# A change to a kernel

A Trainium2 kernel in Tile. Each change is traced through the code before it is run; then its result is given, and at the end why.

## The inputs

From the reference program:

~~~python
D_MODEL = 1024
BATCH = 1
SEQ = 256
DEPTH = 4
N_MIXERS = 3
N_CONV_LAYERS = (DEPTH + 2) // 3
N_POOL_LAYERS = (DEPTH + 1) // 3
N_ATTN_LAYERS = DEPTH // 3
CONV_WIDTH = 3
POOL_WINDOWS = (2, 4, 8, 16)
N_POOL_GROUPS = len(POOL_WINDOWS)
POOL_GROUP_CH = D_MODEL // N_POOL_GROUPS
HEAD_DIM = 128
N_HEADS = D_MODEL // (2 * HEAD_DIM)
Q_BLOCK = 128
NUM_BUCKETS = 32
MAX_DISTANCE = 128
D_FF = ((8 * D_MODEL // 3 + 255) // 256) * 256
EPS = 1e-6
kernel_name = "hybrid_conv_pool_diffattn_encoder"
_drawn_inputs = setup_inputs
def setup_inputs(seed: int = 0) -> dict:
    key = jax.random.key(seed)
    ks = jax.random.split(key, 18)
    n = jax.random.normal
    f32 = jnp.float32
    sd = D_MODEL ** -0.5
    return {
        "x": n(ks[0], (BATCH, SEQ, D_MODEL), f32),
        "norm_g": 1.0 + 0.1 * n(ks[1], (DEPTH, 4, D_MODEL), f32),
        "conv_w_in": sd * n(ks[2], (N_CONV_LAYERS, D_MODEL, 3 * D_MODEL), f32),
        "conv_w": (CONV_WIDTH ** -0.5) * n(ks[3], (N_CONV_LAYERS, CONV_WIDTH, D_MODEL), f32),
        "conv_w_out": sd * n(ks[4], (N_CONV_LAYERS, D_MODEL, D_MODEL), f32),
        "pool_w": (POOL_GROUP_CH ** -0.5) * n(ks[5], (N_POOL_LAYERS, N_POOL_GROUPS, POOL_GROUP_CH, POOL_GROUP_CH), f32),
        "pool_scale": 1.0 + 0.1 * n(ks[6], (N_POOL_LAYERS, D_MODEL), f32),
        "attn_w_qkv": sd * n(ks[7], (N_ATTN_LAYERS, D_MODEL, 3 * D_MODEL), f32),
        "attn_w_o": sd * n(ks[8], (N_ATTN_LAYERS, D_MODEL, D_MODEL), f32),
        "lambda_q1": 0.1 * n(ks[9], (N_ATTN_LAYERS, HEAD_DIM), f32),
        "lambda_k1": 0.1 * n(ks[10], (N_ATTN_LAYERS, HEAD_DIM), f32),
        "lambda_q2": 0.1 * n(ks[11], (N_ATTN_LAYERS, HEAD_DIM), f32),
        "lambda_k2": 0.1 * n(ks[12], (N_ATTN_LAYERS, HEAD_DIM), f32),
        "attn_subln_g": 1.0 + 0.1 * n(ks[13], (N_ATTN_LAYERS, 2 * HEAD_DIM), f32),
        "rel_bias": 0.5 * n(ks[14], (NUM_BUCKETS, N_HEADS), f32),
        "ffn_w_gate": sd * n(ks[15], (DEPTH, D_MODEL, D_FF), f32),
        "ffn_w_up": sd * n(ks[16], (DEPTH, D_MODEL, D_FF), f32),
        "ffn_w_down": (D_FF ** -0.5) * n(ks[17], (DEPTH, D_FF, D_MODEL), f32),
    }
def setup_inputs(seed=0):
    import zlib
    import numpy as np
    out = dict(_drawn_inputs(seed))
    spreads = {}
    factors = {'lambda_q1': 3.224}
    for name, (base, spread) in spreads.items():
        noise = np.random.default_rng([zlib.crc32(name.encode()), seed]).standard_normal(out[name].shape)
        drawn = base * np.exp(spread * noise) if base else spread * noise
        out[name] = __import__('jax').numpy.asarray(drawn.astype(out[name].dtype))
    for name, factor in factors.items():
        out[name] = (out[name] * factor).astype(out[name].dtype)
    return out
~~~

## The kernel

This version passes the check below. Parts that the changes do not touch are left out, as marked.

~~~python
from contextlib import ExitStack
import numpy as np
import concourse.bass as bass
import concourse.tile as tile
from concourse import mybir
from concourse.masks import make_identity
F32 = mybir.dt.float32
F32R = mybir.dt.float32r
BF16 = mybir.dt.bfloat16
I32 = mybir.dt.int32
AF = mybir.ActivationFunctionType
ALU = mybir.AluOpType
AX = mybir.AxisListType
P = 128
D = 1024
S = 256
DFF = 2816
NS = DFF // 256
NH = 4
HD = 128
EPS = 1e-6
WINDOWS = (2, 4, 8, 16)
BUCKET_STARTS = (0, 1, 2, 3, 4, 5, 6, 7, 8, 12, 16, 23, 32, 46, 64, 91)
LAMBDA_INIT = 0.8 - 0.6 * float(np.exp(-0.3 * 2))
RS_MAGIC = 1597463007.0
RS_C = -0.5 * 0.375 * (9.0 / 64.0)
NP = 12
NR = 3
class Pinned:
    def __init__(self, tc, eng):
        self._tc, self._eng = tc, eng
    def __getattr__(self, name):
        f = getattr(self._eng, name)
        def call(*a, **k):
            r = f(*a, **k)
            self._tc.keep_in_program_order(r)
            return r
        return call
class Weights:
    def __init__(self, kb, n):
        self.kb, self.n = kb, n
        self.loaded = self.prepped = self.released = 0
        self.raw, self.split, self.uses = {}, {}, {}
        self.fold = {}
    def load(self):
        if self.loaded >= self.n:
            return
        kb, i = self.kb, self.loaded
        t = kb.wraw.tile([P, 2048], F32, tag="raw", name=f"raw{i}")
        cuts = (0, 512, 1024, 2048) if i == 0 else (0, 2048)
        for a, b in zip(cuts, cuts[1:]):
            kb.SP.dma_start(out=t[:, a:b], in_=kb.w[i][:, a:b])
        self.raw[i] = t
        self.loaded += 1
    def prep(self):
        kb, (i, c) = self.kb, divmod(self.prepped, 2)
        while self.loaded <= i:
            self.load()
        raw = self.raw[i][:, c * 1024 : (c + 1) * 1024]
        if i in self.fold:
            self.fold[i](raw, c)
        hi = kb.wsp.tile([P, 1024], F32R, tag="hi", name=f"hi{i}_{c}")
        lo = kb.wsp.tile([P, 1024], F32R, tag="lo", name=f"lo{i}_{c}")
        n = 512 if i == 0 else 1024
        for a in range(0, 1024, n):
            sl = slice(a, a + n)
            kb.A.copy(hi[:, sl], raw[:, sl])
            kb.V.tensor_tensor(lo[:, sl], raw[:, sl], hi[:, sl].bitcast(F32), op=ALU.subtract)
        self.split[i, c] = (hi, lo)
        self.uses[i, c] = 0
        self.prepped += 1
        if c == 1:
            del self.raw[i]
            while self.loaded < min(self.n, i + 1 + NR):
                self.load()
    def get(self, i, c):
        while self.prepped <= 2 * i + c:
            self.prep()
        return self.split[i, c]
    def used(self, i, c, times=2):
        self.uses[i, c] += 1
        if self.uses[i, c] == times:
            self.released += 1
            del self.split[i, c]
    def pump(self, k):
        for _ in range(k):
            if self.prepped < 2 * self.n and self.prepped - self.released < NP:
                self.prep()
class Kernel:
    def __init__(self, ctx, tc, x, w, gains, taps, pscale, lam, subg, rel, onehot, band, gcol, out):
        self.tc, self.nc = tc, tc.nc
        nc = self.nc
        self.V, self.A, self.T = Pinned(tc, nc.vector), Pinned(tc, nc.scalar), Pinned(tc, nc.tensor)
        self.G, self.SP = Pinned(tc, nc.gpsimd), Pinned(tc, nc.sync)
        self.w, self.gains, self.taps, self.out = w, gains, taps, out
        self.pscale, self.lamv, self.subg, self.rel = pscale, lam, subg, rel
        self.onehot, self.band = onehot, band
        pool = lambda name, bufs=1, **k: ctx.enter_context(tc.tile_pool(name=name, bufs=bufs, **k))
        self.c = pool("c")
        self.wraw = pool("wraw", NR)
        self.wsp = pool("wsp", NP)
        self.gp = pool("gp", 1)
        self.st = pool("st", 12)
        ps = bass.MemoryType.PSUM
        self.ps_acc = pool("ps_acc", 4, space=ps)
# ... lines 106 to 108 left out
        self.wi = 0
        self.W = Weights(self, w.shape[0])
        self.x = self.c.tile([P, 2, D], F32, name="x")
        xv = x.rearrange("(t p) d -> p t d", p=P)
        self.gc = self.c.tile([P, 2, 8], F32, name="gc")
        self.A.dma_start(out=self.gc, in_=gcol)
# ... lines 115 to 118 left out
        self.ident = self.c.tile([P, P], F32, name="ident")
        make_identity(nc, self.ident)
        self.xh = [self.c.tile([P, 8, P], F32R, name=f"xh{t}") for t in range(2)]
        self.xl = [self.c.tile([P, 8, P], F32R, name=f"xl{t}") for t in range(2)]
        self.r2 = [self.c.tile([P, 1], F32, name=f"rstd{t}") for t in range(2)]
        self.xg, self.s2 = [None, None], [None, None]
    def stat(self):
        return self.st.tile([P, 8], F32, tag="st", name="st")
    def pump(self):
        self.W.pump(3)
    def junk(self):
        return self.gp.tile([P, 512], BF16, tag="junk", name="junk")
    def take(self, n):
        i = self.wi
        self.wi += n
        return list(range(i, i + n))
    def acc(self):
        return self.ps_acc.tile([P, 512], F32, tag="acc", name="acc")
    def mm(self):
        return self.ps_mm.tile([P, 512], F32, tag="mm", name="mm")
    def tr(self):
        return self.ps_tr.tile([P, 512], F32, tag="tr", name="tr")
    def gain(self, row, kind):
        g = self.gp.tile([P, D], F32, tag=kind, name=kind)
        self.G.dma_start(out=g, in_=self.gains[row].partition_broadcast(P))
        return g
    def rsqrt(self, s, a, b):
        return self.rsqrts([s], a, b)[0]
    def rsqrts(self, ss, a, b):
        V = self.V
        q = [(s, s[:, 2:3], s[:, 3:4], s[:, 4:5]) for s in ss]
        for s, v, y, t in q:
            if b is None:
                V.tensor_scalar(v, s[:, a : a + 1], EPS, None, op0=ALU.add)
            else:
                V.tensor_scalar(v, s[:, a : a + 1], s[:, b : b + 1], EPS, op0=ALU.add, op1=ALU.add)
        for s, v, y, t in q:
            V.tensor_scalar(y.bitcast(I32), v.bitcast(I32), -0.5, RS_MAGIC, op0=ALU.mult, op1=ALU.add)
        for s, v, y, t in q:
            V.scalar_tensor_tensor(t, y, v, y, op0=ALU.mult, op1=ALU.mult)
        for s, v, y, t in q:
            V.scalar_tensor_tensor(t, t, -10.0 / 3.0, t, op0=ALU.add, op1=ALU.mult)
        for s, v, y, t in q:
            V.scalar_tensor_tensor(y, t, 5.0, y, op0=ALU.add, op1=ALU.mult)
        for s, v, y, t in q:
            V.scalar_tensor_tensor(t, y, v, y, op0=ALU.mult, op1=ALU.mult)
        for s, v, y, t in q:
            V.scalar_tensor_tensor(y, t, -64.0 / 3.0, y, op0=ALU.add, op1=ALU.mult)
        return [x[2] for x in q]
    def split(self, src, hi, lo, act=True):
        if act:
            self.A.copy(hi, src)
        else:
            self.V.tensor_copy(hi, src)
        self.V.tensor_tensor(lo, src, hi.bitcast(F32), op=ALU.subtract)
    def proj(self, t, slab, bank, k0=0, k1=8):
        T = self.T
        for k in range(k0, k1):
            i, c = slab[k // 4], k % 4 // 2
            hi, lo = self.W.get(i, c)
            sl = slice((k % 2) * 512, (k % 2 + 1) * 512)
            xh, xl = self.xh[t][:, k, :], self.xl[t][:, k, :]
            T.matmul(bank, xh, hi[:, sl], start=k == 0, stop=False)
            T.matmul(bank, xh, lo[:, sl], start=False, stop=False)
            T.matmul(bank, xl, hi[:, sl], start=False, stop=k == 7)
            if k % 2:
                self.W.used(i, c)
    def down(self, t, wid, zh, zl, accs, first, last, n_outer=False):
        T = self.T
        order = []
        for c in range(2):
            hi, lo = self.W.get(wid, c)
            order += [(c, zh, hi, 0), (c, zh, hi, 1), (c, zh, lo, 0), (c, zh, lo, 1), (c, zl, hi, 0), (c, zl, hi, 1)]
        if n_outer:
            order.sort(key=lambda o: o[3])
        left = [6, 6]
        for c, z, wt, n in order:
            left[n] -= 1
            T.matmul(
                accs[n],
                z[c],
                wt[:, n * 512 : (n + 1) * 512],
                start=first and left[n] == 5,
                stop=last and left[n] == 0,
            )
        for c in range(2):
            self.W.used(wid, c)
    def transposes(self, bank, srcs):
        for i, s in enumerate(srcs):
            self.T.transpose(bank[:, i * P : (i + 1) * P], s, self.ident)
    def warm(self, b, n):
        for _ in range(n):
            self.T.matmul(b[:, 0:P], self.ident, self.ident, start=True, stop=True)
    def first_transposed(self, t, pump=0):
        banks = [self.acc() for _ in range(4)]
        part = [banks[k % 4][:, (k // 4) * P : (k // 4 + 1) * P] for k in range(8)]
        for k in range(8):
            self.T.transpose(part[k], self.x[:, t, k * P : (k + 1) * P], self.ident)
        for k in range(8):
            xh, g = self.xh[t][:, k, :], self.gc[:, k : k + 1]
            self.A.activation(xh, part[k], AF.Copy, scale=g)
            self.V.scalar_tensor_tensor(
                self.xl[t][:, k, :], part[k], g, xh.bitcast(F32), op0=ALU.mult, op1=ALU.subtract
            )
            if k in (1, 3):
                self.W.pump(pump)
    def first_rstd(self, t):
        s = self.stat()
        self.s2[t] = s
        for h in range(2):
            self.A.activation(
                self.junk(), self.x[:, t, h * 512 : (h + 1) * 512], AF.Square, scale=1.0 / 32,
                accum_out=s[:, h : h + 1],
            )
        self.x_rstd(t)
    def boundary(self, t, m, g_post, g_pre, nxt, rstd=None):
        V, A = self.V, self.A
        s = self.stat()
        mg = self.gp.tile([P, D], F32, tag="mg", name="mg")
        for h in range(2):
            A.activation(self.junk(), m[h], AF.Square, scale=1.0 / 32, accum_out=s[:, h : h + 1])
        H = [slice(0, 512), slice(512, 1024)]
        V.scalar_tensor_tensor(mg[:, H[0]], m[0], RS_C, g_post[:, H[0]], op0=ALU.mult, op1=ALU.mult)
        if rstd is None:
            y = self.rsqrt(s, 0, 1)
        else:
            y, yx = self.rsqrts([s, self.s2[rstd]], 0, 1)
        x = self.x[:, t, :]
        V.scalar_tensor_tensor(x[:, H[0]], mg[:, H[0]], y, x[:, H[0]], op0=ALU.mult, op1=ALU.add)
        if rstd is not None:
            V.tensor_scalar(self.r2[rstd], yx, RS_C, None, op0=ALU.mult)
        V.scalar_tensor_tensor(mg[:, H[1]], m[1], RS_C, g_post[:, H[1]], op0=ALU.mult, op1=ALU.mult)
        if nxt is None:
            ov = self.out.rearrange("(t p) d -> p t d", p=P)
            A.dma_start(out=ov[:, t, H[0]], in_=x[:, H[0]])
            for a in (512, 768):
                sl = slice(a, a + 256)
                V.scalar_tensor_tensor(x[:, sl], mg[:, sl], y, x[:, sl], op0=ALU.mult, op1=ALU.add)
                self.SP.dma_start(out=ov[:, t, sl], in_=x[:, sl])
            return
        V.scalar_tensor_tensor(x[:, H[1]], mg[:, H[1]], y, x[:, H[1]], op0=ALU.mult, op1=ALU.add)
        s2 = self.stat()
        self.s2[t] = s2
        for h in range(2):
            A.activation(self.junk(), x[:, H[h]], AF.Square, scale=1.0 / 32, accum_out=s2[:, h : h + 1])
        if nxt == "pool":
            y2 = self.rsqrt(s2, 0, 1)
            V.tensor_scalar(self.r2[t], y2, RS_C, None, op0=ALU.mult)
            xh, xl = (a[t].rearrange("p c n -> p (c n)") for a in (self.xh, self.xl))
            for h in range(2):
                A.activation(xh[:, H[h]], x[:, H[h]], AF.Copy, scale=self.r2[t])
                V.scalar_tensor_tensor(
                    xl[:, H[h]], x[:, H[h]], self.r2[t], xh[:, H[h]].bitcast(F32), op0=ALU.mult, op1=ALU.subtract
                )
            return
        for h in range(2):
            V.tensor_tensor(mg[:, H[h]], x[:, H[h]], g_pre[:, H[h]], op=ALU.mult)
        self.xg[t] = mg
    def x_transposed(self, t):
        xg = self.xg[t]
        for h in range(2):
            b = self.tr()
            self.transposes(b, [xg[:, (4 * h + i) * P : (4 * h + i + 1) * P] for i in range(4)])
            f = lambda a: a[:, 4 * h : 4 * h + 4, :].rearrange("p c n -> p (c n)")
            self.split(b, f(self.xh[t]), f(self.xl[t]))
    def x_rstd(self, t):
        y = self.rsqrt(self.s2[t], 0, 1)
        self.V.tensor_scalar(self.r2[t], y, RS_C, None, op0=ALU.mult)
    def start(self, slab_a, slab_b, between):
        ba = self.mm()
        self.proj(0, slab_a, ba)
        bb = self.mm()
        self.proj(0, slab_b, bb, 0, 2)
        self.x_transposed(1)
        self.W.pump(1)
        self.proj(0, slab_b, bb, 2, 8)
        between(ba, bb)
        self.x_rstd(1)
    def finish(self, outs, g_post, g_pre, nxt, zs):
        W = self.W
        n = len(zs)
        accs = outs
        for i, (wid, zh, zl, first, pre) in enumerate(zs):
            if pre:
                pre()
            self.down(0, wid, zh(0), zl(0), accs[0], first, i == n - 1, n_outer=i == n - 1)
            if i < n - 1:
                W.pump(2)
        self.boundary(0, accs[0], g_post, g_pre, nxt)
        for i, (wid, zh, zl, first, pre) in enumerate(zs):
            if i == 2 and nxt == "x":
                self.x_transposed(0)
            if pre:
                pre()
            self.down(1, wid, zh(1), zl(1), accs[1], first, i == n - 1, n_outer=i == n - 1)
            if i == 1 and n == 2:
                self.x_transposed(0)
            if i == n - 3 or i == 1 and n == 2:
                if nxt == "x":
                    W.pump(2)
        self.boundary(1, accs[1], g_post, g_pre, nxt, 0 if nxt == "x" else None)
    def ffn(self, pool, g_post, g_pre, nxt, tables=None):
        V, A, W = self.V, self.A, self.W
        slabs, dw = {}, {}
        slabs[0], slabs[1] = self.take(2), self.take(2)
        for s in range(2, NS):
            slabs[s] = self.take(2)
            if s < NS - 1:
                dw[s - 2] = self.take(1)[0]
        for s in range(NS - 3, NS):
            dw[s] = self.take(1)[0]
        hs, hT, pend = {}, {}, []
        accs = None
        def evac(t, s, bank):
            sg = pool.tile([P, 256], F32, tag="sg", name="sg", bufs=2)
            A.activation(sg, bank[:, 0:256], AF.Silu, scale=self.r2[t])
            h = pool.tile([P, 256], F32, tag="h", name="h", bufs=2)
            V.scalar_tensor_tensor(h, bank[:, 256:512], self.r2[t], sg, op0=ALU.mult, op1=ALU.mult)
            hs[t, s] = h
            pend.append((t, s))
        def flush(keep=0):
            while len(pend) > keep:
                t, s = pend.pop(0)
                if s not in hT:
                    hT[s] = (
                        pool.tile([P, 2, S], F32R, tag="hh", name="hh", bufs=4),
                        pool.tile([P, 2, S], F32R, tag="hl", name="hl", bufs=4),
                    )
                h, b = hs.pop((t, s)), self.tr()
                self.transposes(b, [h[:, 0:P], h[:, P : 2 * P]])
                sl = slice(t * P, (t + 1) * P)
                self.split(
                    b[:, 0:256].rearrange("p (c n) -> p c n", c=2), hT[s][0][:, :, sl], hT[s][1][:, :, sl]
                )
        def zpair(s):
            zh = lambda t: [hT[s][0][:, c, t * P : (t + 1) * P] for c in range(2)]
            zl = lambda t: [hT[s][1][:, c, t * P : (t + 1) * P] for c in range(2)]
            return zh, zl
        def between(ba, bb):
            evac(0, 0, ba)
            evac(0, 1, bb)
            flush(1)
            W.pump(2)
        self.start(slabs[0], slabs[1], between)
        if tables:
            next(tables, None)
        accs = [[self.acc(), self.acc()] for _ in range(2)]
        for s in range(2):
            b = self.mm()
            self.proj(1, slabs[s], b)
            evac(1, s, b)
            flush(1)
            self.pump()
        for s in range(2, NS):
            for t in range(2):
                b = self.mm()
                self.proj(t, slabs[s], b)
                evac(t, s, b)
                flush(1)
                self.pump()
            if s == 5 and tables:
                for _ in tables:
                    pass
            if s < NS - 1:
                zh, zl = zpair(s - 2)
                for t in range(2):
                    self.down(t, dw[s - 2], zh(t), zl(t), accs[t], s == 2, False)
                    W.pump(1)
        zs = []
        for s in range(NS - 3, NS):
            zh, zl = zpair(s)
            zs.append((dw[s], zh, zl, False, flush if s == NS - 2 else None))
        self.finish(accs, g_post, g_pre, nxt, zs)
    def conv(self, pool, layer, g_post, g_pre, nxt, cold=False):
        V, A, W = self.V, self.A, self.W
# ... lines 394 to 396 left out
        tp = pool.tile([P, 24], F32, name="taps")
        self.G.dma_start(out=tp, in_=self.taps[layer])
        zh = [pool.tile([P, 4, S], F32R, name=f"zh{j}") for j in range(2)]
        zl = [pool.tile([P, 4, S], F32R, name=f"zl{j}") for j in range(2)]
        uT = pool.tile([P, 4, S + 2], F32, name="uT")
        V.memset(uT[:, :, 0:1], 0.0)
        V.memset(uT[:, :, S + 1 : S + 2], 0.0)
        y = pool.tile([P, 4, S], F32, name="y")
        pend = []
        def evac_cx(t, i, bank):
            cs = pool.tile([P, 256], F32, tag="cs", name="cs", bufs=2)
            A.activation(cs, bank[:, 0:256], AF.Copy, scale=self.r2[t])
            u = pool.tile([P, 256], F32, tag="u", name="u", bufs=2)
# ... lines 410 to 429 left out
        def evac_b(t, j, bank):
            bs = pool.tile([P, 512], F32, tag="bs", name="bs", bufs=2)
            A.activation(bs, bank, AF.Copy, scale=self.r2[t])
            def later():
                b = self.tr()
                self.transposes(b, [bs[:, i * P : (i + 1) * P] for i in range(4)])
                sl = slice(t * P, (t + 1) * P)
                z = pool.tile([P, 4, P], F32, tag="z", name="z")
                V.tensor_tensor(z, b.rearrange("p (c n) -> p c n", c=4), y[:, :, sl], op=ALU.mult)
                self.split(z, zh[j][:, :, sl], zl[j][:, :, sl])
            pend.append(later)
        def flush(keep=0):
            while len(pend) > keep:
                pend.pop(0)()
        def between(ba, bb):
            evac_cx(0, 0, ba)
            evac_cx(0, 1, bb)
            W.pump(2)
            flush(1)
# ... lines 449 to 474 left out
        for nme in names[1 if cold else 2 :]:
            for t in range(2):
                b = self.mm()
                self.proj(t, slabs[nme], b)
                n = len(pend)
                (evac_cx if nme[0] == "c" else evac_b)(t, int(nme[-1]), b)
                flush(len(pend) - n)
                self.pump()
        accs = [[self.acc(), self.acc()] for _ in range(2)]
        zs = []
        for j in range(4):
            f = lambda z, j=j: (lambda t: [z[j // 2][:, 2 * (j % 2) + c, t * P : (t + 1) * P] for c in range(2)])
            if j == 0:
                for t in range(2):
                    self.down(t, ow[0], f(zh)(t), f(zl)(t), accs[t], True, False)
                    flush()
                    W.pump(2)
            else:
                zs.append((ow[j], f(zh), f(zl), False, None))
        self.finish(accs, g_post, g_pre, nxt, zs)
    def pool_tables(self, pool):
        V, G = self.V, self.G
        self.bandh = pool.tile([P, 4, 2, S], F32R, name="bandh")
        self.bandl = pool.tile([P, 4, 2, S], F32R, name="bandl")
        self.sc = pool.tile([P, D], F32, name="sc")
        G.dma_start(out=self.sc, in_=self.pscale[0].partition_broadcast(P))
        for g in range(4):
            bandf = pool.tile([P, 2, S], F32, tag="bandf", name="bandf", bufs=2)
            G.dma_start(out=bandf, in_=self.band[:, g])
            self.split(bandf, self.bandh[:, g], self.bandl[:, g])
        def fold(raw, half):
            for j in range(4):
                g, c = 2 * half + j // 2, j % 2
                sl = slice(j * 256, (j + 1) * 256)
                V.scalar_tensor_tensor(
                    raw[:, sl], raw[:, sl], self.gcp[:, 2 * g + c : 2 * g + c + 1],
                    self.sc[:, g * 256 : (g + 1) * 256], op0=ALU.mult, op1=ALU.mult,
                )
        self.W.fold[self.wi + 3 * NS] = fold
    def pool_mixer(self, pool, g_post, g_pre, nxt):
        V, A, W, T = self.V, self.A, self.W, self.T
        wid = self.take(1)[0]
        banks = [self.mm(), self.mm(), self.tr(), self.tr()]
        spare = self.acc()
        for t in range(2):
            if t == 1:
                self.warm(spare, 24)
            xh, xl = (a[t].rearrange("p c n -> p (c n)") for a in (self.xh, self.xl))
            for g in range(4):
                for k, (xs, band) in enumerate(((xh, self.bandh), (xh, self.bandl), (xl, self.bandh))):
                    for c in range(2):
                        col = slice((2 * g + c) * P, (2 * g + c + 1) * P)
                        T.matmul(
                            banks[g][:, c * S : (c + 1) * S], xs[:, col], band[:, g, t, :],
                            start=t + c + k == 0, stop=t + c + k == 4,
                        )
        ph = pool.tile([P, 8, S], F32R, name="ph")
        pl = pool.tile([P, 8, S], F32R, name="pl")
        for g in range(4):
            f = lambda a: a[:, 2 * g : 2 * g + 2, :].rearrange("p c n -> p (c n)")
            self.split(banks[g], f(ph), f(pl))
        accs = [[self.acc(), self.acc()] for _ in range(2)]
        for t in range(2):
            sl = slice(t * P, (t + 1) * P)
            for g in range(4):
                hi, lo = W.get(wid, g // 2)
                o = accs[t][g // 2][:, (g % 2) * 256 : (g % 2 + 1) * 256]
                for c in range(2):
                    ws = slice((2 * (g % 2) + c) * 256, (2 * (g % 2) + c + 1) * 256)
                    T.matmul(o, ph[:, 2 * g + c, sl], hi[:, ws], start=c + g % 2 == 0, stop=False)
                    T.matmul(o, ph[:, 2 * g + c, sl], lo[:, ws], start=False, stop=False)
                    T.matmul(o, pl[:, 2 * g + c, sl], hi[:, ws], start=False, stop=c + g % 2 == 2)
            for c in range(2):
                W.used(wid, c)
        self.warm(self.mm(), 14)
        for t in range(2):
            self.boundary(t, accs[t], g_post, g_pre, nxt, 0 if t else None)
            if t == 0:
                self.x_transposed(0)
                W.pump(1)
    def attn_tables(self, pool, keep):
        V, A, G = self.V, self.A, self.G
        rel = pool.tile([32, NH], F32, name="rel")
        oh = pool.tile([32, 512], F32, name="oh")
        G.dma_start(out=rel, in_=self.rel)
        G.dma_start(out=oh, in_=self.onehot)
        lv = pool.tile([P, 4, HD], F32, name="lv")
        G.dma_start(out=lv, in_=self.lamv.partition_broadcast(P))
        sgc = pool.tile([P, 256], F32, name="sgc")
        G.dma_start(out=sgc, in_=self.subg[0].partition_broadcast(P))
        yield
        b = self.tr()
        self.T.matmul(b[0:NH, :], rel, oh, start=True, stop=True)
        br = pool.tile([NH, 512], F32, name="br")
        V.tensor_copy(br, b[0:NH, :])
        scr = self.dram.tile([NH, 512], F32, name="scr")
        G.dma_start(out=scr, in_=br)
        self.bias = keep.tile([P, NH, 3 * P], F32, name="bias")
        skew = self.dram.tile([NH, 129 * 512], F32, name="skew")
        for h in range(NH):
            G.dma_start(out=skew[h, 0 : P * 512].rearrange("(p n) -> p n", n=512), in_=scr[h].partition_broadcast(P))
        for h in range(NH):
            o = 255 - P
            src = skew[h, o : o + P * 511].rearrange("(p n) -> p n", n=511)[:, 0 : 3 * P]
            G.dma_start(out=self.bias[:, h, :], in_=src)
        lj = pool.tile([P, HD], F32, name="lj")
        self.ls = keep.tile([P, 2], F32, name="ls")
        for i in range(2):
            V.scalar_tensor_tensor(
                lj, lv[:, 2 * i, :], 1.0, lv[:, 2 * i + 1, :], op0=ALU.mult, op1=ALU.mult,
                accum_out=self.ls[:, i : i + 1],
            )
        self.sgc = keep.tile([P, 256], F32, name="sgc2")
        V.tensor_scalar(self.sgc, sgc, RS_C * (1.0 - LAMBDA_INIT), None, op0=ALU.mult)
    def attn(self, pool, g_post, g_pre, nxt):
        V, A, W, T = self.V, self.A, self.W, self.T
# ... lines 591 to 594 left out
        nl = pool.tile([P, 1], F32, name="nl")
        A.activation(s[:, 2:4], self.ls, AF.Exp)
        V.tensor_scalar(nl, s[:, 3:4], s[:, 2:3], -LAMBDA_INIT, op0=ALU.subtract, op1=ALU.add)
        sgc = self.sgc
        v = {}
        oh = pool.tile([P, 8, S], F32R, name="oh")
        ol = pool.tile([P, 8, S], F32R, name="ol")
        rq = [pool.tile([P, 1], F32, name=f"rq{t}") for t in range(2)]
        tasks, slot, done = [], [0], set()
        qkT = {}
        def add(delay, f, need=(), first=False):
            tasks.append((slot[0] + delay, f, need, first))
        def step():
            slot[0] += 1
            due = [x for x in tasks if x[0] <= slot[0] and done.issuperset(x[2])]
            due.sort(key=lambda x: not x[3])
            tasks[:] = [x for x in tasks if x not in due]
            for x in due:
                x[1]()
        def evac_v(t, j, bank):
            if t == 0:
                v[j] = pool.tile([P, 2, 512], F32, tag="v", name="v")
            A.activation(v[j][:, t, :], bank, AF.Copy, scale=self.r2[t])
            if t == 1:
                add(1, lambda: done.add(j))
        def evac_q(t, h, bank):
            qk = pool.tile([P, 512], F32, tag="qk", name="qk", bufs=2)
            if h == 0:
                V.tensor_scalar(rq[t], self.r2[t], HD**-0.5, None, op0=ALU.mult)
            A.activation(qk[:, 0:256], bank[:, 0:256], AF.Copy, scale=rq[t])
            A.activation(qk[:, 256:512], bank[:, 256:512], AF.Copy, scale=self.r2[t])
            def later():
                b = self.tr()
                self.transposes(b, [qk[:, i * P : (i + 1) * P] for i in range(4)])
                if h not in qkT:
                    qkT[h] = pool.tile([P, 4, S], F32, tag="qkT", name="qkT", bufs=2)
                V.tensor_copy(qkT[h][:, :, t * P : (t + 1) * P], b.rearrange("p (c n) -> p c n", c=4))
                if t == 1:
                    add(1, lambda: logits(h))
            add(2, later)
        def logits(h):
            lgs, ss = [], []
            for qt in range(2):
# ... lines 638 to 643 left out
                lg = pool.tile([P, 2, S], F32, tag="lg", name="lg", bufs=2)
# ... lines 645 to 651 left out
                for u in range(2):
                    A.activation(
                        lg[:, u, :], lg[:, u, :], AF.Exp, bias=s[:, u : u + 1], scale=-1.0,
                        accum_out=s[:, 2 + u : 3 + u],
                    )
                lgs.append(lg)
                ss.append(s)
            add(1, lambda: weights(h, lgs, ss), first=True)
        def weights(h, lgs, ss):
            for s in ss:
                V.reciprocal(s[:, 4:6], s[:, 2:4])
            for s in ss:
                V.tensor_tensor(s[:, 6:7], s[:, 5:6], nl, op=ALU.mult)
            for lg, s in zip(lgs, ss):
                V.tensor_scalar(lg[:, 0, :], lg[:, 0, :], s[:, 4:5], None, op0=ALU.mult)
            for lg, s in zip(lgs, ss):
                V.scalar_tensor_tensor(lg[:, 0, :], lg[:, 1, :], s[:, 6:7], lg[:, 0, :], op0=ALU.mult, op1=ALU.add)
            add(1, lambda: a_transposed(h, lgs))
        def a_transposed(h, lgs):
            b = self.tr()
            self.transposes(b, [lg[:, 0, k * P : (k + 1) * P] for lg in lgs for k in range(2)])
            aT = pool.tile([P, 2, 2, P], F32, tag="aT", name="aT", bufs=2)
            A.copy(aT, b.rearrange("p (q c n) -> p q c n", q=2, c=2))
            add(1, lambda: av(h, aT), (h // 2,))
        def av(h, aT):
            b = self.tr() if h < 2 else self.mm()
            ss = []
            for qt in range(2):
                bq = b[:, qt * 256 : (qt + 1) * 256]
                for k in range(2):
                    T.matmul(
                        bq, aT[:, qt, k, :], v[h // 2][:, k, (h % 2) * 256 : (h % 2 + 1) * 256],
                        start=k == 0, stop=k == 1,
                    )
            for qt in range(2):
                bq = b[:, qt * 256 : (qt + 1) * 256]
                s = self.stat()
                A.activation(self.junk()[:, 0:256], bq, AF.Square, scale=1.0 / 16, accum_out=s[:, 0:1])
                ss.append(s)
            ys = self.rsqrts(ss, 0, None)
            o = pool.tile([P, 2, 256], F32, tag="o", name="o")
            for qt in range(2):
                V.scalar_tensor_tensor(
                    o[:, qt, :], b[:, qt * 256 : (qt + 1) * 256], ys[qt], sgc, op0=ALU.mult, op1=ALU.mult
                )
            add(2, lambda: o_transposed(h, o))
        def o_transposed(h, o):
            b = self.tr()
            self.transposes(b, [o[:, qt, c * P : (c + 1) * P] for c in range(2) for qt in range(2)])
            f = lambda a: a[:, 2 * h : 2 * h + 2, :].rearrange("p c n -> p (c n)")
            self.split(b, f(oh), f(ol))
        def between(ba, bb):
            evac_v(0, 0, ba)
            evac_q(0, 0, bb)
            W.pump(2)
        self.start(slabs["v0"], slabs["q0"], between)
        order = [(1, "v0"), (1, "q0")] + [(t, n) for n in names[2:] for t in range(2)]
        for t, n in order:
            b = self.mm()
            for k in range(0, 8, 4):
                self.proj(t, slabs[n], b, k, k + 4)
                if k:
                    (evac_v if n[0] == "v" else evac_q)(t, int(n[1]), b)
                step()
                W.pump(1)
        accs = [[self.acc(), self.acc()] for _ in range(2)]
        def zf(z, j):
            return lambda t: [z[:, 2 * j + c, t * P : (t + 1) * P] for c in range(2)]
        for j in range(2):
            for t in range(2):
                self.down(t, ow[j], zf(oh, j)(t), zf(ol, j)(t), accs[t], j == 0, False)
                step()
                W.pump(1)
        zs = [(ow[j], zf(oh, j), zf(ol, j), False, step) for j in range(2, 4)]
        self.finish(accs, g_post, g_pre, nxt, zs)
        assert not tasks
    def run(self):
        tc = self.tc
        kinds = ["conv", "ffn", "pool", "ffn", "attn", "ffn", "conv", "ffn"]
        self.A.activation(self.junk()[:, 0:1], self.ident[:, 0:1], AF.Silu)
        self.warm(self.mm(), 8)
        self.first_transposed(0, 1)
        nconv, keep = 0, None
        for i, kind in enumerate(kinds):
            nxt = None if i == 7 else ("pool" if kinds[i + 1] == "pool" else "x")
            g_post = self.gain(2 * i + 1, "gpost") if i else None
            g_pre = self.gain(2 * i + 2, "gpre") if i and nxt == "x" else None
            with ExitStack() as ctx:
                sub = lambda name: ctx.enter_context(tc.tile_pool(name=name, bufs=1))
                if kind == "ffn":
                    tables = None
                    if i in (1, 3):
                        keep = ExitStack()
                        kp = keep.enter_context(tc.tile_pool(name=f"keep{i}", bufs=1))
                    pool = sub(f"sub{i}")
                    if i == 1:
                        tables = iter([self.pool_tables(kp)])
                    if i == 3:
                        tables = self.attn_tables(pool, kp)
                    self.ffn(pool, g_post, g_pre, nxt, tables)
                    continue
                pool = sub(f"sub{i}")
                if kind == "conv":
                    self.conv(pool, nconv, g_post, g_pre, nxt, i == 0)
                    nconv += 1
                elif kind == "pool":
                    self.pool_mixer(pool, g_post, g_pre, nxt)
                else:
                    self.attn(pool, g_post, g_pre, nxt)
            if kind in ("pool", "attn"):
                keep.close()
        assert 2 * self.wi == 2 * self.W.n == self.W.prepped
def pack_weights(i):
    f = lambda a: np.asarray(a)
    out = []
    def slab(parts):
        m = np.concatenate(parts, axis=1).reshape(2, 4, P, 512)
        for h in range(2):
            out.append(np.ascontiguousarray(m[h].transpose(1, 0, 2)).reshape(P, 2048))
    def rows(m, j):
        b = m[256 * j : 256 * (j + 1)].reshape(2, P, D)
        out.append(np.ascontiguousarray(b.transpose(1, 0, 2)).reshape(P, 2048))
    def conv(l):
        w = f(i["conv_w_in"])[l]
        cx = lambda k: slab([w[:, D + 256 * k : D + 256 * (k + 1)], w[:, 2 * D + 256 * k : 2 * D + 256 * (k + 1)]])
        b = lambda k: slab([w[:, 512 * k : 512 * (k + 1)]])
        cx(0), cx(1), b(0), cx(2), cx(3), b(1)
        for j in range(4):
            rows(f(i["conv_w_out"])[l], j)
    def ffn(l):
        g, u, d = f(i["ffn_w_gate"])[l], f(i["ffn_w_up"])[l], f(i["ffn_w_down"])[l]
        gu = lambda s: slab([g[:, 256 * s : 256 * (s + 1)], u[:, 256 * s : 256 * (s + 1)]])
        gu(0), gu(1)
        for s in range(2, NS):
            gu(s)
            if s < NS - 1:
                rows(d, s - 2)
        for s in range(NS - 3, NS):
            rows(d, s)
    def pool():
        w = f(i["pool_w"])[0].reshape(4, 2, P, 256)
        out.append(np.ascontiguousarray(w.transpose(2, 0, 1, 3)).reshape(P, 2048))
    def attn():
        w = f(i["attn_w_qkv"])[0]
        v = lambda j: slab([w[:, 2 * D + 512 * j : 2 * D + 512 * (j + 1)]])
        q = lambda h: slab([w[:, 256 * h : 256 * (h + 1)], w[:, D + 256 * h : D + 256 * (h + 1)]])
        v(0), q(0), q(1), q(2), q(3), v(1)
        for j in range(4):
            rows(f(i["attn_w_o"])[0], j)
# ... lines 801 to 808 left out
    band = np.zeros((4, S, S), np.float32)
    for g, w in enumerate(WINDOWS):
        lo, hi = np.maximum(t - w // 2, 0), np.minimum(t + w - 1 - w // 2, S - 1)
        s = t[:, None]
        inv = np.float32(1) / (hi - lo + 1).astype(np.float32)
        band[g] = np.where((s >= lo) & (s <= hi), inv, np.float32(0)) - (s == t).astype(np.float32)
    band = np.ascontiguousarray(band.reshape(4, 2, P, S).transpose(2, 0, 1, 3))
    return onehot, band
def kernel(**inputs):
# ... lines 818 to 820 left out
    onehot, band = constants()
# ... lines 822 to 836 left out
    args = [nc.dram_tensor(n, a.shape, mybir.dt.from_np(a.dtype), kind="ExternalInput").ap() for n, a in names.items()]
    out = nc.dram_tensor("out_x", (S, D), F32, kind="ExternalOutput").ap()
# ... lines 839 to 843 left out
~~~

## The check

Each version is built for the chip and then run in the instruction-level simulator with its race detector on. The run must end, and the outputs must be finite and agree with the reference within bounds. A version can fail by a data race, a semaphore race, a deadlock, NaN or inf, wrong values, a read of memory that it has not written, or a refusal by the build. The simulator fills memory that was never written with NaN and refuses most reads of bytes that still belong to an earlier tile. Tile gives a tile its slot at its first write; tiles of one tag take their slots in the order in which the code first writes them, while other ready work may be reordered; a deadlock over slots is found when the kernel is built.

## Change 1, to the kernel above

~~~diff
--- before.py
+++ after.py
@@ -42,6 +42,7 @@
         self.loaded = self.prepped = self.released = 0
         self.raw, self.split, self.uses = {}, {}, {}
         self.fold = {}
+        self.half, self.todo = None, []
     def load(self):
         if self.loaded >= self.n:
             return
@@ -52,7 +53,7 @@
             kb.SP.dma_start(out=t[:, a:b], in_=kb.w[i][:, a:b])
         self.raw[i] = t
         self.loaded += 1
-    def prep(self):
+    def begin(self):
         kb, (i, c) = self.kb, divmod(self.prepped, 2)
         while self.loaded <= i:
             self.load()
@@ -61,11 +62,9 @@
             self.fold[i](raw, c)
         hi = kb.wsp.tile([P, 1024], F32R, tag="hi", name=f"hi{i}_{c}")
         lo = kb.wsp.tile([P, 1024], F32R, tag="lo", name=f"lo{i}_{c}")
-        n = 512 if i == 0 else 1024
-        for a in range(0, 1024, n):
-            sl = slice(a, a + n)
-            kb.A.copy(hi[:, sl], raw[:, sl])
-            kb.V.tensor_tensor(lo[:, sl], raw[:, sl], hi[:, sl].bitcast(F32), op=ALU.subtract)
+        return raw, hi, lo
+    def end(self, hi, lo):
+        i, c = divmod(self.prepped, 2)
         self.split[i, c] = (hi, lo)
         self.uses[i, c] = 0
         self.prepped += 1
@@ -73,6 +72,40 @@
             del self.raw[i]
             while self.loaded < min(self.n, i + 1 + NR):
                 self.load()
+    def prep(self):
+        kb, i = self.kb, self.prepped // 2
+        if self.half or self.todo:
+            self.sub(len(self.todo))
+            if self.half:
+                self.cast(1)
+                self.sub(1)
+            return
+        raw, hi, lo = self.begin()
+        n = 512 if i == 0 else 1024
+        for a in range(0, 1024, n):
+            sl = slice(a, a + n)
+            kb.A.copy(hi[:, sl], raw[:, sl])
+            kb.V.tensor_tensor(lo[:, sl], raw[:, sl], hi[:, sl].bitcast(F32), op=ALU.subtract)
+        self.end(hi, lo)
+    def cast(self, k):
+        for _ in range(k):
+            if self.half is None:
+                if self.prepped == 2 * self.n or self.prepped - self.released + len(self.todo) // 2 >= NP:
+                    return
+                assert not self.todo
+                self.half = (0, *self.begin())
+            c, raw, hi, lo = self.half
+            sl = slice(c * 512, (c + 1) * 512)
+            self.kb.A.copy(hi[:, sl], raw[:, sl])
+            self.todo.append((c, raw, hi, lo))
+            self.half = None if c else (1, raw, hi, lo)
+    def sub(self, k):
+        for _ in range(min(k, len(self.todo))):
+            c, raw, hi, lo = self.todo.pop(0)
+            sl = slice(c * 512, (c + 1) * 512)
+            self.kb.V.tensor_tensor(lo[:, sl], raw[:, sl], hi[:, sl].bitcast(F32), op=ALU.subtract)
+            if c:
+                self.end(hi, lo)
     def get(self, i, c):
         while self.prepped <= 2 * i + c:
             self.prep()
@@ -231,49 +264,64 @@
                 accum_out=s[:, h : h + 1],
             )
         self.x_rstd(t)
-    def boundary(self, t, m, g_post, g_pre, nxt, rstd=None):
-        V, A = self.V, self.A
+    def boundary(self, t, m, g_post, g_pre, nxt, rstd=None, fill=()):
+        V, A, W = self.V, self.A, self.W
+        fill = [*fill, 0, 0, 0, 0]
         s = self.stat()
         mg = self.gp.tile([P, D], F32, tag="mg", name="mg")
+        x = self.x[:, t, :]
+        H = [slice(0, 512), slice(512, 1024)]
+        def post(h):
+            V.scalar_tensor_tensor(mg[:, H[h]], m[h], RS_C, g_post[:, H[h]], op0=ALU.mult, op1=ALU.mult)
+        def add(sl):
+            V.scalar_tensor_tensor(x[:, sl], mg[:, sl], y, x[:, sl], op0=ALU.mult, op1=ALU.add)
+        def pre(h):
+            if nxt == "x":
+                V.tensor_tensor(mg[:, H[h]], x[:, H[h]], g_pre[:, H[h]], op=ALU.mult)
         for h in range(2):
             A.activation(self.junk(), m[h], AF.Square, scale=1.0 / 32, accum_out=s[:, h : h + 1])
-        H = [slice(0, 512), slice(512, 1024)]
-        V.scalar_tensor_tensor(mg[:, H[0]], m[0], RS_C, g_post[:, H[0]], op0=ALU.mult, op1=ALU.mult)
+        W.sub(fill[0])
+        post(0)
+        W.sub(fill[1])
+        W.cast(sum(fill[2:]))
         if rstd is None:
             y = self.rsqrt(s, 0, 1)
         else:
             y, yx = self.rsqrts([s, self.s2[rstd]], 0, 1)
-        x = self.x[:, t, :]
-        V.scalar_tensor_tensor(x[:, H[0]], mg[:, H[0]], y, x[:, H[0]], op0=ALU.mult, op1=ALU.add)
-        if rstd is not None:
-            V.tensor_scalar(self.r2[rstd], yx, RS_C, None, op0=ALU.mult)
-        V.scalar_tensor_tensor(mg[:, H[1]], m[1], RS_C, g_post[:, H[1]], op0=ALU.mult, op1=ALU.mult)
+        add(H[0])
+        pre(0)
+        post(1)
         if nxt is None:
             ov = self.out.rearrange("(t p) d -> p t d", p=P)
             A.dma_start(out=ov[:, t, H[0]], in_=x[:, H[0]])
             for a in (512, 768):
                 sl = slice(a, a + 256)
-                V.scalar_tensor_tensor(x[:, sl], mg[:, sl], y, x[:, sl], op0=ALU.mult, op1=ALU.add)
+                add(sl)
                 self.SP.dma_start(out=ov[:, t, sl], in_=x[:, sl])
             return
-        V.scalar_tensor_tensor(x[:, H[1]], mg[:, H[1]], y, x[:, H[1]], op0=ALU.mult, op1=ALU.add)
+        add(H[1])
+        pre(1)
+        if rstd is not None:
+            V.tensor_scalar(self.r2[rstd], yx, RS_C, None, op0=ALU.mult)
         s2 = self.stat()
         self.s2[t] = s2
         for h in range(2):
             A.activation(self.junk(), x[:, H[h]], AF.Square, scale=1.0 / 32, accum_out=s2[:, h : h + 1])
-        if nxt == "pool":
-            y2 = self.rsqrt(s2, 0, 1)
-            V.tensor_scalar(self.r2[t], y2, RS_C, None, op0=ALU.mult)
-            xh, xl = (a[t].rearrange("p c n -> p (c n)") for a in (self.xh, self.xl))
-            for h in range(2):
-                A.activation(xh[:, H[h]], x[:, H[h]], AF.Copy, scale=self.r2[t])
-                V.scalar_tensor_tensor(
-                    xl[:, H[h]], x[:, H[h]], self.r2[t], xh[:, H[h]].bitcast(F32), op0=ALU.mult, op1=ALU.subtract
-                )
+        if nxt == "x":
+            self.xg[t] = mg
+            W.sub(fill[2])
             return
+        W.sub(fill[2])
+        y2 = self.rsqrt(s2, 0, 1)
+        V.tensor_scalar(self.r2[t], y2, RS_C, None, op0=ALU.mult)
+        xh, xl = (a[t].rearrange("p c n -> p (c n)") for a in (self.xh, self.xl))
         for h in range(2):
-            V.tensor_tensor(mg[:, H[h]], x[:, H[h]], g_pre[:, H[h]], op=ALU.mult)
-        self.xg[t] = mg
+            A.activation(xh[:, H[h]], x[:, H[h]], AF.Copy, scale=self.r2[t])
+        W.sub(fill[3])
+        for h in range(2):
+            V.scalar_tensor_tensor(
+                xl[:, H[h]], x[:, H[h]], self.r2[t], xh[:, H[h]].bitcast(F32), op0=ALU.mult, op1=ALU.subtract
+            )
     def x_transposed(self, t):
         xg = self.xg[t]
         for h in range(2):
@@ -288,29 +336,37 @@
         ba = self.mm()
         self.proj(0, slab_a, ba)
         bb = self.mm()
-        self.proj(0, slab_b, bb, 0, 2)
+        self.proj(0, slab_b, bb, 0, 4)
         self.x_transposed(1)
         self.W.pump(1)
-        self.proj(0, slab_b, bb, 2, 8)
+        self.proj(0, slab_b, bb, 4, 8)
         between(ba, bb)
         self.x_rstd(1)
     def finish(self, outs, g_post, g_pre, nxt, zs):
         W = self.W
         n = len(zs)
         accs = outs
-        for i, (wid, zh, zl, first, pre) in enumerate(zs):
+        def tile(t, i):
+            wid, zh, zl, first, pre = zs[i]
             if pre:
                 pre()
-            self.down(0, wid, zh(0), zl(0), accs[0], first, i == n - 1, n_outer=i == n - 1)
+            self.down(t, wid, zh(t), zl(t), accs[t], first, i == n - 1, n_outer=i == n - 1)
+        for i in range(n):
+            tile(0, i)
             if i < n - 1:
                 W.pump(2)
+        if nxt == "pool":
+            tile(1, 0)
+            self.boundary(0, accs[0], g_post, g_pre, nxt, None, (0, 0, 1, 1))
+            for i in range(1, n):
+                tile(1, i)
+            self.boundary(1, accs[1], g_post, g_pre, nxt, None, (0, 0, 1, 1))
+            return
         self.boundary(0, accs[0], g_post, g_pre, nxt)
-        for i, (wid, zh, zl, first, pre) in enumerate(zs):
+        for i in range(n):
             if i == 2 and nxt == "x":
                 self.x_transposed(0)
-            if pre:
-                pre()
-            self.down(1, wid, zh(1), zl(1), accs[1], first, i == n - 1, n_outer=i == n - 1)
+            tile(1, i)
             if i == 1 and n == 2:
                 self.x_transposed(0)
             if i == n - 3 or i == 1 and n == 2:
@@ -376,9 +432,8 @@
                 evac(t, s, b)
                 flush(1)
                 self.pump()
-            if s == 5 and tables:
-                for _ in tables:
-                    pass
+            if tables:
+                next(tables, None)
             if s < NS - 1:
                 zh, zl = zpair(s - 2)
                 for t in range(2):
@@ -492,16 +547,12 @@
             else:
                 zs.append((ow[j], f(zh), f(zl), False, None))
         self.finish(accs, g_post, g_pre, nxt, zs)
-    def pool_tables(self, pool):
+    def pool_tables(self, pool, wid):
         V, G = self.V, self.G
         self.bandh = pool.tile([P, 4, 2, S], F32R, name="bandh")
         self.bandl = pool.tile([P, 4, 2, S], F32R, name="bandl")
         self.sc = pool.tile([P, D], F32, name="sc")
         G.dma_start(out=self.sc, in_=self.pscale[0].partition_broadcast(P))
-        for g in range(4):
-            bandf = pool.tile([P, 2, S], F32, tag="bandf", name="bandf", bufs=2)
-            G.dma_start(out=bandf, in_=self.band[:, g])
-            self.split(bandf, self.bandh[:, g], self.bandl[:, g])
         def fold(raw, half):
             for j in range(4):
                 g, c = 2 * half + j // 2, j % 2
@@ -510,7 +561,15 @@
                     raw[:, sl], raw[:, sl], self.gcp[:, 2 * g + c : 2 * g + c + 1],
                     self.sc[:, g * 256 : (g + 1) * 256], op0=ALU.mult, op1=ALU.mult,
                 )
-        self.W.fold[self.wi + 3 * NS] = fold
+        self.W.fold[wid] = fold
+        raws = []
+        for g in range(5):
+            if g < 4:
+                raws.append(pool.tile([P, 2, S], F32, tag="bandf", name="bandf", bufs=2))
+                G.dma_start(out=raws[g], in_=self.band[:, g])
+            yield
+            if g:
+                self.split(raws[g - 1], self.bandh[:, g - 1], self.bandl[:, g - 1])
     def pool_mixer(self, pool, g_post, g_pre, nxt):
         V, A, W, T = self.V, self.A, self.W, self.T
         wid = self.take(1)[0]
@@ -530,9 +589,12 @@
                         )
         ph = pool.tile([P, 8, S], F32R, name="ph")
         pl = pool.tile([P, 8, S], F32R, name="pl")
+        W.cast(1)
+        f = lambda a, g: a[:, 2 * g : 2 * g + 2, :].rearrange("p c n -> p (c n)")
         for g in range(4):
-            f = lambda a: a[:, 2 * g : 2 * g + 2, :].rearrange("p c n -> p (c n)")
-            self.split(banks[g], f(ph), f(pl))
+            A.copy(f(ph, g), banks[g])
+            V.tensor_tensor(f(pl, g), banks[g], f(ph, g).bitcast(F32), op=ALU.subtract)
+        W.cast(1)
         accs = [[self.acc(), self.acc()] for _ in range(2)]
         for t in range(2):
             sl = slice(t * P, (t + 1) * P)
@@ -548,10 +610,11 @@
                 W.used(wid, c)
         self.warm(self.mm(), 14)
         for t in range(2):
-            self.boundary(t, accs[t], g_post, g_pre, nxt, 0 if t else None)
             if t == 0:
+                self.boundary(0, accs[0], g_post, g_pre, nxt, None, (1, 1, 2))
                 self.x_transposed(0)
-                W.pump(1)
+            else:
+                self.boundary(1, accs[1], g_post, g_pre, nxt, 0)
     def attn_tables(self, pool, keep):
         V, A, G = self.V, self.A, self.G
         rel = pool.tile([32, NH], F32, name="rel")
@@ -562,7 +625,8 @@
         G.dma_start(out=lv, in_=self.lamv.partition_broadcast(P))
         sgc = pool.tile([P, 256], F32, name="sgc")
         G.dma_start(out=sgc, in_=self.subg[0].partition_broadcast(P))
-        yield
+        for _ in range(4):
+            yield
         b = self.tr()
         self.T.matmul(b[0:NH, :], rel, oh, start=True, stop=True)
         br = pool.tile([NH, 512], F32, name="br")
@@ -668,13 +732,13 @@
                 V.scalar_tensor_tensor(lg[:, 0, :], lg[:, 1, :], s[:, 6:7], lg[:, 0, :], op0=ALU.mult, op1=ALU.add)
             add(1, lambda: a_transposed(h, lgs))
         def a_transposed(h, lgs):
-            b = self.tr()
+            b = self.acc()
             self.transposes(b, [lg[:, 0, k * P : (k + 1) * P] for lg in lgs for k in range(2)])
             aT = pool.tile([P, 2, 2, P], F32, tag="aT", name="aT", bufs=2)
             A.copy(aT, b.rearrange("p (q c n) -> p q c n", q=2, c=2))
             add(1, lambda: av(h, aT), (h // 2,))
         def av(h, aT):
-            b = self.tr() if h < 2 else self.mm()
+            b = self.acc()
             ss = []
             for qt in range(2):
                 bq = b[:, qt * 256 : (qt + 1) * 256]
@@ -721,7 +785,7 @@
             for t in range(2):
                 self.down(t, ow[j], zf(oh, j)(t), zf(ol, j)(t), accs[t], j == 0, False)
                 step()
-                W.pump(1)
+                W.pump(1 + j)
         zs = [(ow[j], zf(oh, j), zf(ol, j), False, step) for j in range(2, 4)]
         self.finish(accs, g_post, g_pre, nxt, zs)
         assert not tasks
@@ -745,7 +809,7 @@
                         kp = keep.enter_context(tc.tile_pool(name=f"keep{i}", bufs=1))
                     pool = sub(f"sub{i}")
                     if i == 1:
-                        tables = iter([self.pool_tables(kp)])
+                        tables = self.pool_tables(kp, self.wi + 3 * NS)
                     if i == 3:
                         tables = self.attn_tables(pool, kp)
                     self.ffn(pool, g_post, g_pre, nxt, tables)
~~~

### Trace

1. Hunk by hunk.
- `Weights`: `prep` splits into `begin`/`end`; new `cast` (half-tile hi copies on A) and `sub` (lo subtracts on V), with state `half`, `todo`; tags hi, lo, raw.
- `boundary`: `fill` argument, gain multiply moved to `pre(h)`, `r2[rstd]` written later; tags mg, st, junk.
- `start`: split at k=4 instead of 2.
- `finish`: the "pool" case puts `tile(1, 0)` ahead of `boundary(0, ...)`.
- `ffn`: one `next(tables, None)` per s.
- `pool_tables`: becomes a generator; tag bandf (2 slots).
- `pool_mixer`: two `W.cast(1)`, fills (1, 1, 2).
- `attn_tables`: four yields.
- `a_transposed` and `av`: PSUM tag acc in place of tr and mm.
- `attn` down loop: `W.pump(1 + j)`.
- `run`: `self.pool_tables(kp, self.wi + 3 * NS)`.

2. Can `assert not self.todo` fire? In the "pool" `finish`, fill (0, 0, 1, 1) casts two halves, and `W.sub(fill[2])`, `W.sub(fill[3])` drain both. In `pool_mixer`, two casts leave at most two entries; any `prep` reached by `get` drains them first, and `sub(1)`, `sub(1)` drain them before `cast(2)`. If the NP guard returns early, `todo` stays empty. After `cast(2)`, `W.sub(fill[2])` with 2 drains again. The assertion holds.

3. Is a weight tile complete when `get` hands it out? `self.split[i, c]` is set only in `end`, which `sub` calls when `c` is 1, after both hi copies and both lo subtracts are written. `begin` runs the fold once per half. `raw[i]` is deleted in `end` only, and `todo` holds its own reference. Closed by `if c: self.end(hi, lo)`.

4. Table generators. `next` runs once after `start` and once for each s = 2..10, ten times. `pool_tables` has five yields and ends at the sixth (s=6); bandf 0 is split after bandf 1 is loaded and before bandf 2, so two slots suffice. The fold id is `self.wi + 3 * NS` = 10 + 33 = 43, taken before `ffn` calls `take`, the same moment as before. `attn_tables` continues on its fifth call, s=5, as before. No fault.

5. `boundary`. `pre(0)` overwrites mg's first half after `add(H[0])` has read it; both are on V. With `nxt` "pool" or None the guard `if nxt == "x"` keeps `g_pre=None` unread. The new operands (SBUF on A, SBUF and PSUM on V) keep the former forms. `y` is bound before `add` is called.

6. `attn`: question, do the acc slots suffice now? The pool is `self.ps_acc = pool("ps_acc", 4, space=ps)`, four slots. `accs` holds four acc tiles to the end, and `step` also runs inside the down loop. The slot times must be worked out. `names` is in left-out lines; `pack_weights` lays the slabs as v0, q0, q1, q2, q3, v1, and weights are prepared in that order. Thus the order entries are e0=(1,v0), e1=(1,q0), e2,e3=q1, e4,e5=q2, e6,e7=q3, e8=(0,v1), e9=(1,v1). Each entry calls `step` twice; the evacuation of entry e runs at slot 2e+1.

7. Head times. For t=1 of head h the evacuation is at slot 3+4h, `later` at 5+4h, `logits` at 6+4h, `weights` at 7+4h, `a_transposed` at 8+4h, `av` from 9+4h.
- h=0: `av` at 9. h=1: `av` at 13. Both need `done` to hold 0, set at slot 2.
- h=2: `a_transposed` at 16, `av` due 17, but it needs 1 in `done`.
- h=3: `a_transposed` at 20, `av` due 21.
- `evac_v(1, 1)` is in e9 at slot 19, so `done.add(1)` runs in step 20. The list `due` of step 20 was formed earlier, so `av(2)` is not in it.
Step 21 therefore runs `av(2)` and `av(3)`, in that list order. It is the first `step` of the down loop, after `self.down(0, ow[0], ...)`. Both add `o_transposed` at 23.

8. First writes of tag acc from there: accs[0][0] and accs[0][1] in `down(0, ow[0])`; then the bank of av(2); the bank of av(3); then accs[1][0] and accs[1][1] in `down(1, ow[0])`. The bank of `a_transposed(3)` is released by its `A.copy`. The two accs[0] tiles live until `boundary(0, ...)`. Two slots stay for av(2) and av(3); accs[1] must take over exactly those two.

9. When is av(3)'s bank released? Its last reader is the `V.scalar_tensor_tensor(o[:, qt, :], b[...], ...)`. That writes `o = pool.tile([P, 2, 256], F32, tag="o", name="o")`, with no `bufs`, from `pool = sub(...)`, where `bufs=1`. So o(3) can be written only when o(2) is released. The last reader of o(2) is `o_transposed(2)` at step 23, on T.

10. T's program order: av(2), av(3), `down(1, ow[0])`, [step 22], `down(0, ow[1])`, [step 23] the transposes of o(2). `Pinned` calls `keep_in_program_order` on each, so the transposes cannot move ahead. V is pinned as well. The chain:
- accs[1][1], in `down(1, ow[0])`, waits for av(3)'s slot;
- that slot waits for V's write of o(3);
- that write waits for the single "o" slot;
- that slot waits for T's transposes of o(2), which stand behind `down(1, ow[0])` on T.
This is a cycle.

11. Could another slot free accs[1][1]? av(2)'s bank is read out into o(2) and freed, which serves accs[1][0]. accs[0][0] and accs[0][1] end only with `boundary(0, ...)`, later still on T's side because it needs the rest of `down(0, ...)`. No fifth slot exists. In the code before, `b = self.tr() if h < 2 else self.mm()` put av(2) and av(3) on the mm tag. There `down(1, ow[0])` waited on neither, T reached the transposes at step 23, and o(3) was then written; the one o slot caused a delay, not a cycle. That agrees with the passing result.

12. Remaining places. `W.pump(1 + j)` is bounded by NP. `start` shifts two k values of `proj` ahead of the transposes; bank `bb` stays one accumulation with `start=k == 0`, `stop=k == 7`. The "pool" `finish` issues `tile(1, 0)` into accs[1] while `boundary(0, ...)` reads accs[0], which are other banks. The Trainium skill's PSUM page lets different banks be accessed by two engines at once. No further fault.

13. Weighing: the one finding is the acc cycle in `attn`, certain on every schedule since T and V are both pinned and the slots follow first-write order. It depends on no value and on no left-out line beyond the slab order that `pack_weights` shows. The forecast is a deadlock over slots, reported when the kernel is built.

Verdict before the run: it deadlocks (chance of passing: 4 in 100).

### Result

The version deadlocked.

~~~text
DeadlockException: Deadlock detected!
Tile gpost_5298 (needed by I-5299, InstDMACopy from kernel.py::35) is waiting for a slot of tag 'gpost' (without tag= or offset=, a tile's tag is its name) of pool 'gp' (bufs=1); all of that tag's slots are held by gpost_4269.
Tile raw101_5082 (needed by I-5083, InstDMACopy from kernel.py::35) is waiting for a slot of tag 'raw' of pool 'wraw' (bufs=3); all of that tag's slots are held by raw100_4980, raw98_4866, raw99_4917.
Tile acc_5009 (needed by I-5085, InstMatmult from kernel.py::35) is waiting for a slot of tag 'acc' (without tag= or offset=, a tile's tag is its name) of pool 'ps_acc' (bufs=4); all of that tag's slots are held by acc_5006, acc_5007, acc_5008, acc_5050.
Tile o_5075 (needed by I-5076, InstTensorScalarPtr from kernel.py::35) is waiting for a slot of tag 'o' (without tag= or offset=, a tile's tag is its name) of pool 'sub4' (bufs=1); all of that tag's slots are held by o_5047.
If the tiles on a line above must be live at the same time, raise bufs= for their tag or give some of them another tag.
  line 903, in kernel: with tile.TileContext(nc) as tc, ExitStack() as ctx:
~~~

## Trying a fix

Steps 9 and 10 of the trace found this cycle: acc_5009 is accs[1][1], acc_5050 is av(3)'s bank, o_5047 and o_5075 are o(2) and o(3). The gpost and raw waits queue behind it. The late heads need a bank outside acc; mm costs no SBUF.

~~~diff
--- before.py
+++ after.py
@@ -739,5 +739,5 @@
             add(1, lambda: av(h, aT), (h // 2,))
         def av(h, aT):
-            b = self.acc()
+            b = self.acc() if h < 2 else self.mm()
             ss = []
             for qt in range(2):
~~~

With av(2) and av(3) on mm, accs[1] needs only slots that earlier heads have freed, so T reaches the transposes of o(2) and V then writes o(3). Those two mm tiles were first written at the same steps in the passing version. The transposes and the early heads keep acc. The remaining risk is a second fault in the later layers or in the split weight preparation, which the build had hidden; none is seen. Chance of passing: 88 in 100.

The patched version passed the check.

The run confirms that the cycle is gone; the patched version was not run on a chip. The patch cures it and gives up the move to acc for `av` of heads 2 and 3. "only slots that earlier heads have freed" is too narrow: the last four acc tiles before `accs` include `a_transposed(3)`'s, freed by its `A.copy`. The mm slot count is left out; the single "o" slot stays. "The late heads need a bank outside acc" is too strict as far as the chain goes: a second "o" slot, if SBUF had room for it beside the other pools, would let o(3) be written before the transposes of o(2) and so break the same chain, though that was not run.

## Why change 1 failed

The rule comes from the code and the message: a slot is freed by its tile's last access, here a read, and pinned instructions of one engine cannot overtake. A tile whose reader waits behind later work of an engine therefore must not hold a slot which that work needs.

Before the change, `self.tr() if h < 2 else self.mm()` kept `av` of the late heads off the accumulators' tag.

On a chip. The build stops while the instructions are being ordered, so no program exists and nothing reaches a chip.

The trace in hindsight. The trace's forecast was right. Step 10 decided it, with the times worked out in 7 and the one-slot "o" tag of 9.

One number is false, in step 4: "10 + 33 = 43". `pack_weights` appends two entries for each of conv's six slabs and four `rows`, 16 in all, so the fold id is 16 + 33 = 49. The conclusion there stands, because `self.wi + 3 * NS` is read before `ffn` calls `take`, as before.

Step 6 inferred the order of the left-out `names` from `pack_weights`; the reported tiles agree with it. Step 11 held that with the two late heads on mm the cycle does not arise, and the patched version bears this out.

To carry over. When temporary tiles move onto the tag of long-lived tiles, list that tag's first writes in order. For each temporary, follow its last reader through any tag whose slots may all be held, as the one "o" slot is here, and check that no instruction needed to free that slot stands later on the pinned engine that is waiting.
